# A change to a kernel

A Trainium2 kernel in Tile for eight cores. Each change is traced through the code before it is run; then its result is given, and at the end why.

## The inputs

From the reference program:

~~~python
D_MODEL = 1024
BATCH = 1
SEQ = 512
DEPTH = 1
CHUNK = 64
EPS = 1e-6
ATT_HEADS = 16
ATT_KV_HEADS = 2
HEAD_DIM = 64
ATT_GROUP = ATT_HEADS // ATT_KV_HEADS
ATT_WIDTH = ATT_HEADS * HEAD_DIM
KV_WIDTH = ATT_KV_HEADS * HEAD_DIM
WINDOW = 128
WINDOW_CHUNKS = WINDOW // CHUNK
KEY_BLOCK = (WINDOW_CHUNKS + 1) * CHUNK
ROPE_DIM = HEAD_DIM // 4
ROPE_THETA = 500000.0
SG_BLOCK = 128
SG_GROUPS = 8
SG_WIDTH = 1024
SG_GROUP_WIDTH = SG_WIDTH // SG_GROUPS
N_BRANCHES = 2
IN_SIZES = [ATT_WIDTH, KV_WIDTH, KV_WIDTH, ATT_WIDTH,
            SG_WIDTH, SG_WIDTH, SG_WIDTH,
            N_BRANCHES * D_MODEL]
IN_WIDTH = int(sum(IN_SIZES))
IN_SPLITS = [int(s) for s in np.cumsum(IN_SIZES)[:-1]]
N_META = 16
D_MIX = D_MODEL
D_POOL = D_MIX // 4
POOL_WINDOWS = (2, 4, 8, 16)
POOL_GROUPS = len(POOL_WINDOWS)
POOL_GW = D_POOL // POOL_GROUPS
D_CONV = D_MIX // 4
CONV_K = 31
D_RNN = D_MIX - D_POOL - D_CONV
RG_HEADS = 8
RG_HD = D_RNN // RG_HEADS
RG_CONV_K = 4
RG_C = 8.0
def setup_float32(seed=0):
    out = dict(first_inputs(seed))
    for name, value in second_inputs(seed + 1).items():
        if name != "x":
            out[name + "_2"] = value
    return out
def setup_float32(seed=0):
    import zlib
    import numpy as np
    out = dict(_drawn_inputs(seed))
    spreads = {}
    factors = {'b_merge': 23.925,
     'att_sinks': 48.332,
     'sg_ln_g': 8.0,
     'sg_ln_b': 40.453,
     'convb_dw_b_2': 5.869,
     'convb_ln_g_2': 3.67,
     'convb_ln_b_2': 8.0,
     'rg_b_a_2': 62.499,
     'rg_b_x_2': 42.084,
     'sg_b': 3.02}
    for name, (base, spread) in spreads.items():
        noise = np.random.default_rng([zlib.crc32(name.encode()), seed]).standard_normal(out[name].shape)
        drawn = base * np.exp(spread * noise) if base else spread * noise
        out[name] = __import__('jax').numpy.asarray(drawn.astype(out[name].dtype))
    for name, factor in factors.items():
        out[name] = (out[name] * factor).astype(out[name].dtype)
    return out
def setup_inputs():
    return {k: jnp.asarray(v).astype(jnp.bfloat16) for k, v in setup_float32(0).items()}
~~~

## The kernel

This version passes the check below. Parts that the changes do not touch are left out, as marked.

~~~python
import numpy as np
import ml_dtypes
from concourse import mybir, bass
A = mybir.AluOpType
AF = mybir.ActivationFunctionType
AX = mybir.AxisListType
bf = mybir.dt.bfloat16
f32 = mybir.dt.float32
EPS = 1e-6
SH = ("core_a", "core_b", "hbm")
NB = 2
TB = 512 // NB
# ... lines 13 to 53 left out
def kernel(tc, ins, outs):
# ... lines 55 to 64 left out
    ve, sc, gp, pe = nc.vector, nc.scalar, nc.gpsimd, nc.tensor
    with tc.sbuf_pool(name="sb", bufs=1) as P, tc.sbuf_pool(name="wk", bufs=2) as W, tc.psum_pool(name="psm", bufs=3) as PM, \
            tc.psum_pool(name="pss", bufs=2) as PS, tc.psum_pool(name="pst", bufs=1) as PT, tc.psum_pool(name="psg", bufs=1) as PG, tc.psum_pool(name="psw", bufs=1) as PC:
        TEMPS = ("tza", "tzs", "szs", "gu", "qb", "qt", "qr", "kb", "kt", "kr", "y1", "y2", "sq", "sqt", "a2", "ib", "mu",
                 "aa", "th", "tri", "xc", "bgr", "bt", "bv", "csq", "cg", "c2", "ct", "gg", "tb", "zc", "relu", "jk", "rd",
                 "hid", "xn", "mix", "vn", "x2", "h4", "pay", "out", "ag", "sg", "y")
        SHARE = {"wdn": "hT", "mj": "junk", "pay70": "wq", "pay71": "wkk", "pay72": "wza", "pay73": "wzs", "outp0": "wga", "outp1": "wgs"}
# ... lines 72 to 82 left out
        def mmps():
            return PM.tile([128, 512], f32, name="mm")
        def msps():
            return PS.tile([128, 512], f32, name="ms")
        dma = nc.sync.dma_start
        xta = T([128, 4, 1024], bf, "xt")
        xt = [xta[:, t, :] for t in range(4)]
# ... lines 90 to 96 left out
        dma(out=xt[0], in_=x_d[0:128, :])
        dma(out=cst[:, 0:320], in_=bfc_d[:, 0:320])
        dma(out=rowa[:], in_=ins["norm_g"][0].rearrange("(k p) -> k p", p=128))
        for t in range(1, 4):
            dma(out=xt[t], in_=x_d[t * 128:(t + 1) * 128, :])
# ... lines 102 to 114 left out
        rows = T([48, 128], bf, "rows")
        rowb = T([8, 128], bf, "rowb")
        gp.memset(rowb[:], 0.0)
        gp.memset(rows[:], 0.0)
# ... lines 119 to 150 left out
        wof = T([128, 4, 128], bf, "wof")
        wo2 = T([128, 8, 128], bf, "wo2")
        gfb = T([128, 128], bf, "gfb")
        def load_mid():
            dma(out=meta[:], in_=ins["meta_tokens_2"][:, :])
            dma(out=rows[8:16, :], in_=ins["mix_norm_g_2"][0].rearrange("(k p) -> k p", p=128))
            dma(out=rows[17:18, :], in_=ins["mix_norm_g_2"][:, bass.ds(pid * 128, 128)])
            dma(out=rows[18:19, :], in_=ins["final_g"][:].unsqueeze(0))
            dma(out=rows[19:20, :], in_=ins["mlp_norm_g_2"][:, :])
            for c0 in (0, 64):
                dma(out=rows[34:35, c0:c0 + 64], in_=ins["rg_conv_b_2"][:, :])
            dma(out=rows[35:36, 0:64], in_=ins["rg_b_a_2"][:, :])
            dma(out=rows[35:36, 64:128], in_=ins["rg_b_x_2"][:, :])
            dma(out=rows[36:37, 0:64], in_=ins["rg_lambda_2"][:, :])
            dma(out=rows[37:41, 64:128], in_=ins["rg_conv_w_2"][0])
            dma(out=rows[41:42, 32:64], in_=ins["convb_dw_b_2"][:, :])
            dma(out=rows[42:43, 32:64], in_=ins["convb_ln_g_2"][:, :])
            dma(out=rows[43:44, 32:64], in_=ins["convb_ln_b_2"][:, :])
            dma(out=rows[44:46, :], in_=ins["pool_scale_2"][0].rearrange("(k p) -> k p", p=128))
# ... lines 170 to 172 left out
            dma(out=wof[:], in_=wo2_d[0:512, :].rearrange("(k p) n -> p k n", p=128))
            dma(out=wo2[64:128, :, :], in_=wo2_d[512:1024, :].rearrange("(k p) n -> p k n", p=64))
# ... lines 175 to 185 left out
        late = dict(wo=wo, wo2=wo2)
# ... lines 187 to 202 left out
        hT = T([128, 8, 512], bf, "hT")
        dmy = T([128, 2], f32, "dmy")
        ve.memset(dmy[:], 0.0)
        def table(func, gate):
            sc.activation(dmy[0:1, 1:2], gate, func, scale=0.0)
        table(AF.Gelu, dmy[0:1, 0:1])
# ... lines 209 to 226 left out
        def mkcols(src, n, name):
            t = T([128, n], f32, name)
            tp = PT.tile([128, 1024], bf, name="tp")
            pe.transpose(tp[:, 0:n], src[:], identb[0:n, 0:n])
            ve.tensor_copy(t[:], tp[:, 0:n])
            return t
        K = {}
        def C(i, n=1, lo=0, hi=128):
            return K["cols"][lo:hi, i:i + n]
        def prep_bias():
            colb = mkcols(rowb, 8, "colb")
# ... lines 238 to 249 left out
            q.a2a(cc, "w2", 0, w2s[:])
            late["wi2"] = q.buf("w2", 0)
        onec = T([128, 1], bf, "onec")
        ve.memset(onec[:], 1.0)
        onrow = T([1, 128], f32, "onrow")
        ve.memset(onrow[:], 1.0)
        def prep_sg1():
            wT = T([128, 128], bf, "sgwT")
            tp = PT.tile([128, 1024], bf, name="tp")
            pe.transpose(tp[:, 0:128], sgw[:], identb)
            ve.tensor_copy(wT[:], tp[:, 0:128])
            gp.memset(wT[64:128, 0:64], 0.0)
            br = T([1, 128], f32, "brow")
            gp.tensor_copy(br[:], sgr[0:1, :])
            bs = T([1, 128], f32, "bsrow")
            gp.tensor_copy(bs[:], sgbr[:])
            return wT, br, bs
        def prep_sg2(sg1):
            ps = msps()
            pe.matmul(ps[0:1, 0:128], onec[:], sg1[0][:], start=True, stop=True)
            wi = T([1, 128], f32, "wirow")
            ve.tensor_copy(wi[:], ps[0:1, 0:128])
            return wi
        def prep_sg3(sg1, wi):
            wT, br, bs = sg1
            ps2 = msps()
            pe.matmul(ps2[:, 0:128], br[:], wi[:], start=True, stop=False)
            pe.matmul(ps2[:, 0:128], onrow[:], bs[:], start=False, stop=True)
            rc = T([128, 128], f32, "rconst")
            ve.tensor_scalar(rc[:], ps2[:, 0:128], 0.5, None, A.mult)
            return wT, rc
        def prep_rg():
            lam = C(36, lo=0, hi=64)
            t = T([64, 6], f32, "rgt")
            ve.tensor_scalar(t[:, 0:1], lam, -1.0, None, A.mult)
            ve.tensor_tensor(t[:, 1:2], lam, t[:, 0:1], A.max)
            sc.activation(t[:, 2:3], t[:, 1:2], AF.Exp, scale=-1.0)
            return t
        def prep_rg_l(t):
            sc.activation(t[:, 3:4], t[:, 2:3], AF.Ln, bias=1.0)
        def rg_sq(b):
            s = S[b]
            m0, N, p0, q0 = geo(b)
            s["c2"] = T([64, TB], bf, f"c2{b}")
            sc.activation(s["c2"][:], cxh[0:64, 3 + q0:3 + q0 + TB], AF.Square, scale=0.044715 ** 0.5)
        def rg_c2(b):
            s = S[b]
            m0, N, p0, q0 = geo(b)
            ve.scalar_tensor_tensor(s["c2"][:], s["c2"][:], 1.0, cxh[0:64, 3 + q0:3 + q0 + TB], A.add, A.mult)
        def rg_ct(b):
            s = S[b]
            s["ct"] = T([64, TB], bf, f"ct{b}")
            sc.activation(s["ct"][:], s["c2"][:], AF.Tanh, scale=0.7978845608028654)
        def prep_rg_b(t):
            ve.scalar_tensor_tensor(t[:, 4:5], t[:, 0:1], 0.0, t[:, 3:4], A.max, A.add)
            o = T([64, 2], f32, "rgsp")
            ve.tensor_scalar(o[:, 0:1], t[:, 4:5], -4.0, None, A.mult)
            ve.tensor_scalar(o[:, 1:2], t[:, 4:5], 4.0, None, A.mult)
            return o
        acc = T([128, 4], f32, "acc")
        rst = T([128, 8], f32, "rst")
        junk = T([128, 1024], bf, "junk")
        S = [dict() for _ in range(NB)]
        NCH = TB // 64
        lnst = T([128, 4, 6], f32, "lnst")
        vgs = [T([128, 128], f32, f"vgt{t}") for t in range(4)]
        gu = T([128, 512], bf, "guall")
        def square(t):
            sc.activation(junk[:], xt[t], AF.Square, accum_out=acc[:, t:t + 1])
        def rstd_a(t):
            ve.tensor_scalar(rst[:, t:t + 1], acc[:, t:t + 1], 1.0 / 1024, EPS, A.mult, A.add)
            powm(rst[:, 4 + t:5 + t], rst[:, t:t + 1])
        def rstd_b(t):
# ... lines 323 to 345 stand in the diff
        def A_st(t):
            ve.bn_stats(lnst[:, t, :], vgs[t][:])
        def A_u(h):
            if h == 0:
                K["pu"] = PC.tile([128, 512], f32, name="pcv")
            sl = slice(h * 256, (h + 1) * 256)
            for k in range(8):
                pe.matmul(K["pu"][:, sl], wu_[:, k, :], hT[:, k, sl], start=k == 0, stop=k == 7)
        def A_u_ev():
            sc.activation(gu[:], K["pu"][:], AF.Gelu)
        def proj(w):
            ps = mmps()
            for k in range(8):
                pe.matmul(ps[:], w[:, k, :], hT[:, k, :], start=k == 0, stop=k == 7)
            return ps
        def rope_cp(ps, b, name):
            qb = K[name, b] = T([128, TB], bf, f"{name}b{b}")
            sc.copy(qb[:], ps[:, b * TB:(b + 1) * TB])
        def rope(ps, b, name):
            sl = slice(b * TB, (b + 1) * TB)
            if (name, b) not in K:
                rope_cp(ps, b, name)
            qb = K[name, b]
            ps2 = msps()
            pe.matmul(ps2[:, 0:TB], rotm, qb[:], start=True, stop=True)
            t1 = T([128, TB], bf, f"{name}t{b}")
            t2 = T([128, TB], bf, f"{name}r{b}")
            ve.tensor_tensor(t1[:], qb[:], ropec[:, sl], A.mult)
            ve.tensor_tensor(t2[:], ps2[:, 0:TB], ropes[:, sl], A.mult)
            return t1, t2
        def rope_q(ps, b):
            t1, t2 = rope(ps, b, "q")
            for j in range(2):
                pr = slice(64 * j, 64 * j + 64)
                ve.tensor_tensor(qbd[pr, b * NCH:(b + 1) * NCH, 64 * j:64 * j + 64],
                                 t1[pr, :].rearrange("p (c n) -> p c n", n=64),
                                 t2[pr, :].rearrange("p (c n) -> p c n", n=64), A.add)
        def rope_k(ps, b):
            t1, t2 = rope(ps, b, "k")
            ve.tensor_tensor(kk[:, b * TB:(b + 1) * TB], t1[:], t2[:], A.add)
        def A_v():
            ps = K["pv"] = msps()
            for t in range(4):
                for k in range(8):
                    pe.matmul(ps[:, t * 64:(t + 1) * 64], hT[:, k, t * 128:(t + 1) * 128], wvv[:, k, 0:64],
                              start=k == 0, stop=k == 7)
        def A_v_ev():
            ps = K["pv"]
            sc.copy(vpad[:, :, 64:128], ps[:, 0:256].rearrange("p (t c) -> p t c", c=64))
        def gate_za_mm(lo=0, hi=8):
            if lo == 0:
                K["pza"] = mmps()
            for k in range(lo, hi):
                pe.matmul(K["pza"][:], wza[:, k, :], hT[:, k, :], start=k == 0, stop=k == 7)
        def gate_za_ev():
            K["tza"] = T([128, 512], bf, "tzaa")
            sc.activation(K["tza"][:], K["pza"][:], AF.Tanh, scale=0.5)
            K["sza"] = T([128, 512], bf, "szaa")
        def gate_za_mul(b):
            sl = slice(b * TB, (b + 1) * TB)
            ve.scalar_tensor_tensor(K["sza"][:, sl], K["tza"][:, sl], 1.0, K["pza"][:, sl], A.add, A.mult)
        def gate_zs_mm():
            K["pzs"] = proj(wzs)
        def gate_zs_ev():
            K["tzs"] = T([128, 512], bf, "tzsa")
            sc.activation(K["tzs"][:], K["pzs"][:], AF.Tanh, scale=0.5)
            K["szs"] = T([128, 512], bf, "szsa")
            K["su"] = T([128, 512], bf, "sua")
        def gate_zs_mul(b):
            sl = slice(b * TB, (b + 1) * TB)
            ve.scalar_tensor_tensor(K["szs"][:, sl], K["tzs"][:, sl], 1.0, K["pzs"][:, sl], A.add, A.mult)
        def gate_su(b):
            sl = slice(b * TB, (b + 1) * TB)
            ve.tensor_tensor(K["su"][:, sl], gu[:, sl], K["szs"][:, sl], A.mult)
        def gate_mm(nm, b):
            w = wga if nm == "tga" else wgs
            ps = K["p" + nm, b] = mmps()
            for k in range(8):
                pe.matmul(ps[:, 0:TB], w[:, k, :], hT[:, k, b * TB:(b + 1) * TB], start=k == 0, stop=k == 7)
        def gate_ev(nm, b):
            j = 0 if nm == "tga" else 1
            S[b][nm] = T([128, TB], bf, f"{nm}a_{b}")
            sc.activation(S[b][nm][:], K["p" + nm, b][:, 0:TB], AF.Tanh, scale=0.5, bias=K["bmh"][:, j:j + 1])
        def warm(src, n, mm=False):
            w = src.shape[-1]
            if src is zt:
                w = 512
            wt = mmps() if mm else PT.tile([128, 512], f32, name="wrm", tag="tp")
            for _ in range(n):
                pe.matmul(wt[:, 0:w], src[:, 0:128], src[:, 0:w], start=True, stop=True)
        M = [dict() for _ in range(4)]
        def at_s(m, pool):
            ps = pool.tile([128, 512], f32, name={id(PG): "pg", id(PC): "pcv", id(PM): "mm"}[id(pool)])
# ... lines 439 to 455 left out
        def at_exp(m):
            ps, wid, mx = M[m]["ps"], M[m]["wid"], M[m]["mx"]
            dn = M[m]["dn"] = T([128, 6], f32, f"dn{m}")
            for par in range(2):
                n = 2 * m + par
                c0 = (64 if par else 0) if m > 0 else 128
                sc.activation(pt[:, n, c0:c0 + wid[par]], ps[:, par * 256:par * 256 + wid[par]], AF.Exp,
                              bias=mx[:, 2 + par:3 + par], scale=0.125, accum_out=dn[:, par:par + 1])
# ... lines 464 to 472 left out
        def at_tp(m):
            kts = (0, 1) if m > 0 else (1,)
            tp = M[m]["tp"] = PG.tile([128, 1024], bf, name="tpg", tag="pg") if m % 2 else PT.tile([128, 1024], bf, name="tp")
# ... lines 476 to 479 left out
        def at_ev(m):
            tp = M[m]["tp"]
            pT = M[m]["pT"] = T([128, 512], bf, f"pT{m}")
            if m > 0:
                sc.copy(pT[:], tp[:, 0:512])
            else:
                tv = tp[:, 0:512].rearrange("p (a b) -> p a b", a=2)[:, :, 128:256]
                sc.copy(pT[:].rearrange("p (a b) -> p a b", a=2)[:, :, 128:256], tv)
        def at_o(m):
            b = m // 2
            mi = m % 2
            if mi == 0:
                S[b]["op"] = msps()
# ... lines 493 to 527 left out
        def sg_mm(b, wT):
            z = S[b]["z"] = msps()
# ... lines 530 to 539 left out
        def C_mm(b, q, nm):
            s = S[b]
            w = wso if nm == "sg" else wao
            ps = s["p" + nm] = mmps()
# ... lines 544 to 557 left out
        def prep_D():
            ve.memset(og[:, 0:1], 1.0)
            ve.tensor_tensor(og[:, 1:2], C(18), C(18), A.mult)
            ve.tensor_tensor(gm[:], C(18), C(17), A.mult)
            xoT = T([128, 512], f32, "xoT")
            tp = PT.tile([128, 1024], bf, name="tp")
            for t in range(4):
                pe.transpose(tp[:, t * 128:(t + 1) * 128], xo[:, t, :], identb)
            sc.copy(xoT[:], tp[:, 0:512])
            return xoT
        def D_a(b, cc, q, xoT):
            wo = late["wo"]
            s = S[b]
            ps = mmps()
# ... lines 572 to 575 left out
            ve.scalar_tensor_tensor(x2[:], ps[:, 0:TB], 0.5, xoT[:, b * TB:(b + 1) * TB], A.mult, A.add)
            sq = T([128, TB], bf, f"sq{b}")
            sc.activation(sq[:], x2[:], AF.Square)
            pay = T([128, TB], bf, f"pay3{b}")
            s["x2"] = x2
            ve.tensor_scalar(pay[:], x2[:], gm[:, 0:1], None, A.mult)
            q.send(cc, "x2", b, pay[:])
            s["sq2"] = sq
        def D_b(b, cc, q):
            s = S[b]
            sq = s["sq2"]
            st = msps()
            for i in range(TT):
                pe.matmul(st[:, 2 * i:2 * i + 2], sq[:, i * 128:(i + 1) * 128], og[:], start=True, stop=True)
            pst = T([128, 2 * TT], f32, f"pst{b}")
            ve.tensor_copy(pst[:], st[:, 0:2 * TT])
            s["pst"] = pst
            q.send(cc, "st2", b, pst[:])
        def prep_cof():
            tp = PT.tile([128, 1024], bf, name="tp")
            pe.transpose(tp[:, 0:16], cof[:], identb[0:16, 0:16])
            cofc = T([128, 16], bf, "cofc")
            for lo in range(0, 128, 32):
                ve.tensor_scalar(cofc[lo:lo + 32, :], tp[lo:lo + 32, 0:16], 0.5 if lo % 64 else 1.0, None, A.mult)
            return cofc
        def prep_E(cofc):
            cw = T([128, 16, 64], bf, "cw")
            gp.tensor_tensor(cw[:], i64.unsqueeze(1).to_broadcast([128, 16, 64]), cofc[:].unsqueeze(2).to_broadcast([128, 16, 64]),
                             A.mult)
            return dict(cw=cw)
        def prep_E2(E):
            dg = E["dg"] = T([128, 4, 128], bf, "dg")
            cr = T([128, 4], bf, "cr")
            ve.tensor_copy(cr[:], C(37, 4))
            ve.tensor_tensor(dg[:].rearrange("p k (h c) -> p k h c", h=2),
                             identb[:, 64:128].unsqueeze(1).unsqueeze(1).to_broadcast([128, 4, 2, 64]),
                             cr[:].unsqueeze(2).unsqueeze(3).to_broadcast([128, 4, 2, 64]), A.mult)
            E["bax"] = T([128, 1], f32, "bax")
            ve.tensor_scalar(E["bax"][:], C(35), 0.5, None, A.mult)
        def prep_meta():
            mj = T([16, 1024], bf, "mj")
            ma = T([16, 4], f32, "ma")
            sc.activation(mj[:], meta[:], AF.Square, accum_out=ma[:, 0:1])
            return ma
        def prep_meta_a(ma):
            ve.tensor_scalar(ma[:, 1:2], ma[:, 0:1], 1.0 / 1024, EPS, A.mult, A.add)
            powm(ma[:, 2:3], ma[:, 1:2])
            return ma
        def prep_meta_b(ma):
            tp = PT.tile([128, 1024], bf, name="tp")
            for k in range(8):
                pe.transpose(tp[:, k * 16:(k + 1) * 16], meta[:, k * 128:(k + 1) * 128], identb[0:16, 0:16])
            g0 = q.full("x2", 0)
            ve.tensor_tensor(g0[:, :, 0:NM], tp[:, 0:128].rearrange("p (k n) -> p k n", k=8),
                             C(8, 8).unsqueeze(2).to_broadcast([128, 8, NM]), A.mult)
            ps = msps()
            pe.matmul(ps[:, 0:16], ma[:, 2:3].to_broadcast([16, 128]), eye[0:16, 0:16], start=True, stop=True)
            row0 = T([128, NM + TB], f32, "row0")
            ve.tensor_copy(row0[:, 0:NM], ps[:, 0:16])
            return row0
        def prep_Gw():
            for kt in range(2):
                ve.tensor_scalar(wof[:, kt, :], wof[:, kt, :], C(44 + kt), None, A.mult)
        def prep_G():
            tp = PT.tile([128, 1024], bf, name="tp")
            pbT = T([128, 2, 128], bf, "pbT")
            cpT = T([128, 2, 256], bf, "cpT")
            for kt in range(2):
                pe.transpose(tp[:, kt * 128:(kt + 1) * 128], pbd[:, kt, :], identb)
            for ct in range(2):
                for dt in range(2):
                    o = 256 + dt * 256 + ct * 128
                    pe.transpose(tp[:, o:o + 128], cpw[:, ct, dt * 128:(dt + 1) * 128], identb)
            sc.copy(pbT[:].rearrange("p a b -> p (a b)"), tp[:, 0:256])
            sc.copy(cpT[:].rearrange("p a b -> p (a b)"), tp[:, 256:768])
# ... lines 651 to 674 stand in the diff
        def projB(b, q):
            wi2 = late["wi2"]
            s = S[b]
            g = q.full("x2", b)
            m0, N, p0, q0 = geo(b)
            s["psb"] = mmps()
            s["psB"] = s["psb"][:, 0:N]
            for k in range(8):
                pe.matmul(s["psB"][0:96, :], wi2[:, k, 128:224], g[:, k, 0:N], start=k == 0, stop=k == 7)
        def projA(b, q):
            wi2 = late["wi2"]
            s = S[b]
            g = q.full("x2", b)
            m0, N, p0, q0 = geo(b)
            s["psA"] = s["psb"][:, 256:256 + N] if b > 0 else mmps()[:, 0:N]
            for k in range(8):
                pe.matmul(s["psA"], wi2[:, k, 0:128], g[:, k, 0:N], start=k == 0, stop=k == 7)
        def norm_a(b, q):
            s = S[b]
            red = T([128, 2 * TT], f32, f"red{b}")
            ve.tensor_reduce(red[:], q.buf("st2", b).rearrange("p r c -> p c r"), AX.X, A.add)
            s["red"] = red
            rv = red[:].rearrange("p (i c) -> p c i", c=2)
            rb = T([128, 3 * TT], f32, f"rb{b}")
            s["rb"] = rb
            ve.tensor_scalar(rb[:, 0:TT], rv[:, 0, :], EPS / 1024, EPS * EPS, A.mult, A.add)
            ve.scalar_tensor_tensor(rb[:, TT:2 * TT], rv[:, 1, :], 1.0 / 1024, rb[:, 0:TT], A.mult, A.add)
            powm(rb[:, 2 * TT:], rb[:, TT:2 * TT])
        def norm_b(b, E):
            s = S[b]
            m0, N, p0, q0 = geo(b)
            rb = s["rb"]
            pr = msps()
            for i in range(TT):
                pe.matmul(pr[:, i * 128:(i + 1) * 128], rb[:, 2 * TT + i:2 * TT + i + 1].to_broadcast([128, 128]), eye[:],
                          start=True, stop=True)
            s["row"] = E["row0"] if b == 0 else T([128, TB], f32, f"row{b}")
            ve.tensor_copy(s["row"][:, m0:N], pr[:, 0:TB])
        def norm_c(b):
            s = S[b]
            m0, N, p0, q0 = geo(b)
            c0 = 30 + p0
            ve.tensor_tensor(pu[0:96, c0:c0 + N], s["psB"][0:96, :], s["row"][0:96, 0:N], A.mult)
        def norm_bt(b):
            s = S[b]
            m0, N, p0, q0 = geo(b)
            c0 = 30 + p0
            s["bt"] = T([64, N], bf, f"bt{b}")
            sc.activation(s["bt"][32:64, :], pu[64:96, c0:c0 + N], AF.Tanh, scale=0.5)
        def norm_d(b):
            s = S[b]
            m0, N, p0, q0 = geo(b)
            ve.tensor_tensor(cxh[:, 3 + p0:3 + p0 + N], s["psA"], s["row"][:, 0:N], A.mult)
        def norm_e(b):
            s = S[b]
            m0, N, p0, q0 = geo(b)
            c0 = 30 + p0
            ve.scalar_tensor_tensor(pu[32:64, c0:c0 + N], s["bt"][32:64, :], 1.0, pu[32:64, c0:c0 + N], A.add, A.mult)
            ve.tensor_copy(pu[64:128, c0 - 1:c0 - 1 + N], pu[0:64, c0:c0 + N])
        def rg_conv(b, E, rg):
            s = S[b]
            m0, N, p0, q0 = geo(b)
            pc = msps()
            for k in range(4):
                pe.matmul(pc[:, 0:N], E["dg"][:, k, :], cxh[:, p0 + k:p0 + k + N], start=k == 0, stop=k == 3)
            s["xc"] = T([128, N], bf, f"xc{b}")
            ve.tensor_scalar(s["xc"][:], pc[:, 0:N], C(34), None, A.add)
        def rg_gate(b, E, rg):
            s = S[b]
            m0, N, p0, q0 = geo(b)
            pg = PG.tile([128, 512], f32, name="pg")
            pe.matmul(pg[:, 0:N], wax[:], s["xc"][0:64, :], start=True, stop=True)
            tri = T([128, N], f32, f"tri{b}")
            sc.activation(tri[:], pg[:, 0:N], AF.Tanh, scale=0.5, bias=E["bax"][:, 0:1])
            s["aa"] = T([64, N], f32, f"aa{b}")
            s["th"] = T([64, N], f32, f"th{b}")
            s["tri"] = tri
            sc.activation(s["aa"][:], tri[0:64, :], AF.Exp, scale=rg[:, 0:1], bias=rg[:, 0:1])
            sc.activation(s["th"][:], tri[0:64, :], AF.Tanh, scale=rg[:, 1:2], bias=rg[:, 1:2])
        def conv_mm(b, E, lo=0, hi=16):
            s = S[b]
            m0, N, p0, q0 = geo(b)
            if lo == 0:
                s["pcv"] = PC.tile([128, 512], f32, name="pcv")
            pcv = s["pcv"]
            for j in range(lo, hi):
                kp = 128 if j < 15 else 64
                pe.matmul(pcv[0:64, 0:TB], E["cw"][0:kp, j, :], pu[0:kp, q0 + 2 * j:q0 + 2 * j + TB], start=j == 0, stop=j == 15)
        def conv_ev(b):
            s = S[b]
            pcv = s["pcv"]
# ... lines 766 to 768 left out
            sc.activation(s["csq"][cs_, :], pcv[cs_, 0:TB], AF.Square, bias=C(41, lo=32, hi=64))
            sc.activation(s["cv"][cs_, :], pcv[cs_, 0:TB], AF.Identity, bias=C(41, lo=32, hi=64))
        def conv_st(b, cc, q):
            s = S[b]
            st = msps()
# ... lines 774 to 780 left out
        def pool_ev(b):
            s = S[b]
            sc.copy(s["pay4"][0:32, :], s["pcv"][0:32, 0:TB])
        def rg_a(b):
# ... lines 785 to 788 left out
            ve.scalar_tensor_tensor(a2[:], a2[:], 1.0, s["th"][:], A.add, A.mult)
# ... lines 790 to 797 left out
        def rg_mu(b):
# ... lines 799 to 801 left out
            sc.activation(s["mu"][:], s["a2"][:], AF.Sqrt, scale=0.0625)
# ... lines 803 to 833 left out
        def prep_F():
            ve.tensor_scalar(lnh[cs_, :], C(42, 2, 32, 64), 0.5, None, A.mult)
# ... lines 836 to 855 left out
        def ln_b(b, j):
# ... lines 857 to 861 left out
            pr = msps()
# ... lines 863 to 872 left out
        def ln_t(b):
# ... lines 874 to 876 left out
            sc.activation(tb[cs_, :], cv, AF.Tanh, scale=lnh[cs_, 0:1], bias=lnh[cs_, 1:2])
# ... lines 878 to 882 left out
        def G_a(b, cc, q):
            wo2 = late["wo2"]
            s = S[b]
            ps = mmps()
            g = q.buf("mix", b)
            for r in range(8):
                pe.matmul(ps[:, 0:TB], wo2[:, r, :], g[:, r, :], start=r == 0, stop=r == 7)
# ... lines 890 to 896 left out
        def G_b(b, cc, q):
            s = S[b]
            st = msps()
# ... lines 900 to 904 left out
            tp = msps()
# ... lines 906 to 908 left out
            sc.copy(s["x3t"][:], tp[:, 0:TB])
        def H_up(b, q, ms):
# ... lines 911 to 915 left out
            for m in ms:
                ps = mmps()
# ... lines 918 to 927 left out
        def H_dn(b, i, cc, q):
# ... lines 929 to 933 left out
            for n0, nw, on_act in ((0, 4, True), (4, 2, False), (6, 2, True)) if last else ((0, 4, True), (4, 4, False)):
                ps = mmps()
# ... lines 936 to 939 left out
                src = ps[:, 0:nw * 128].rearrange("p (a b) -> p a b", a=nw)
                if on_act:
                    sc.activation(o, src, AF.Copy, scale=red[:, 2 * TT + i:2 * TT + i + 1])
                else:
                    ve.tensor_scalar(o, src, red[:, 2 * TT + i:2 * TT + i + 1], None, A.mult)
            q.a2a(cc, "dn", b * TT + i, pay[:])
        def I_(t, cc, q):
# ... lines 947 to 949 left out
            ps = msps()
# ... lines 951 to 957 left out
            ve.tensor_tensor(pay[:, 0:128], h4[:], gfb[:], A.mult)
            q.send(cc, "fin", t, pay[:])
        def J_(t, cc, q):
            g = q.buf("fin", t)
            red = T([128, 3], f32, f"redf{t}")
            ve.tensor_reduce(red[:, 0:1], g[:, :, 128:130].bitcast(f32).rearrange("p r c -> p c r"), AX.X, A.add)
            sc.activation(red[:, 1:2], red[:, 0:1], AF.Sqrt, scale=1.0 / 1024, bias=epsc[:, 0:1])
            ve.reciprocal(red[:, 2:3], red[:, 1:2])
            o = T([128, 8, 128], bf, f"outp{t % 2}")
            nh = 2
            for h in range(nh):
                k = 8 // nh
                ve.tensor_scalar(o[:, h * k:h * k + k, :], g[:, h * k:h * k + k, 0:128], red[:, 2:3], None, A.mult)
                eng = nc.scalar if t == 3 and h == 1 else nc.sync
                eng.dma_start(out=outs[0][0, t * 128:(t + 1) * 128, h * k * 128:(h + 1) * k * 128],
                              in_=o[:, h * k:h * k + k, :].rearrange("p a b -> p (a b)"))
        class X:
            def __init__(self):
                self.bufs = {}
                self.off = {}
                self.idx = {}
                self.tiles = []
            def store(self, name, w, dt):
                t = T([128, 8, w], dt, name)
                self.tiles.append(t)
                return t
            def make(self, name, b, t, lo, w):
                self.bufs[name, b] = (t, lo, w)
                self.idx[name, b] = len(self.idx)
            def buf(self, name, b):
                t, lo, w = self.bufs[name, b]
                return t[:, :, lo:lo + w]
            def full(self, name, b):
                t, lo, w = self.bufs[name, b]
                return t[:, :, 0:lo + w]
            def send(self, cc, name, b, src, **kw):
                dst = acq = self.buf(name, b)
                if name == "fin":
                    dst = dst.bitcast(mybir.dt.uint16)
                    src = src.bitcast(mybir.dt.uint16)
                sem = cc.sems[self.idx[name, b]]
                kw = kw or dict(repeat="R p f -> S p R f")
                inc = cc.remote_dma_broadcast_einops(dst, src, remote_sem=sem, **kw)
                cc.wait_inc(sem, inc, acquire=[acq])
            def a2a(self, cc, name, b, src):
                self.send(cc, name, b, src, rearrange="R p S f -> S p R f")
        q = X()
        q.make("ln", 0, q.store("g_ln", 24, f32), 0, 24)
        q.make("w2", 0, q.store("wi2", 224, bf), 0, 224)
        for b in range(NB):
            g1 = q.store(f"gA{b}", TB, bf)
            g2 = q.store(f"gB{b}", TB, bf)
            g3 = q.store(f"gC{b}", TB, bf)
            pre = NM if b == 0 else 0
            g4 = q.store(f"gD{b}", max(pre + TB, TT * 130), bf)
            q.make("sg", b, g1, 0, TB)
            q.make("ag", b, g2, 0, TB)
            q.make("y", b, g3, 0, TB)
            q.make("x2", b, g4, pre, TB)
            q.make("st2", b, q.store(f"gS{b}", 2 * TT, f32), 0, 2 * TT)
            q.make("st3", b, q.store(f"gU{b}", TT, f32), 0, TT)
            q.make("cst", b, q.store(f"gE{b}", 2 * TT, f32), 0, 2 * TT)
            q.make("mix", b, g1, 0, TB)
            q.make("x3", b, g2, 0, TB)
            for i in range(TT):
                q.make("dn", b * TT + i, g3, i * 128, 128)
                q.make("fin", b * TT + i, g4, i * 130, 130)
        with tc.collective(replica_groups=G, shared_outs=[t[:] for t in q.tiles], sems=len(q.idx)) as cc:
            with tc.manual_schedule():
                warm(zt, 10)
                for t in range(4):
                    square(t)
                rstd_a(0)
# ... lines 1031 to 1049 stand in the diff
                prep_bias()
                sg1 = prep_sg1()
                A_u(0)
                rope_q(psq, 0)
                rope_q(psq, 1)
                A_u(1)
                A_u_ev()
                sg2 = prep_sg2(sg1)
                psk = proj(wkk)
                rope_cp(psk, 0, "k")
                rope_cp(psk, 1, "k")
                A_vs(2)
                rope_k(psk, 0)
                A_vs(3)
                rope_k(psk, 1)
                table(AF.Exp, vgs[3][0:1, 0:1])
                at_s(0, PG)
                at_max(0)
                A_st(2)
                A_st(3)
                q.send(cc, "ln", 0, lnst[:].rearrange("p a b -> p (a b)"))
                load_mid()
                w2_pack(cc, q)
                at_s(1, PM)
                at_s(3, PC)
                at_s(2, PM)
                A_v()
                at_max(1)
                at_exp(0)
                A_v_ev()
                at_max(2)
                at_exp(1)
                at_max(3)
                at_exp(2)
                gate_zs_mm()
                at_norm(0)
                ln_stat(q)
                at_tp(0)
                at_ev(0)
                gate_zs_ev()
                at_exp(3)
                at_norm(1)
                gate_za_mm(0, 4)
                sgp = prep_sg3(sg1, sg2)
                at_tp(1)
                at_ev(1)
                gate_zs_mul(0)
                gate_su(0)
                at_norm(2)
                ln_vn()
                ln_vn2(0)
                ln_vn2(1)
                gate_za_mm(4, 8)
                gate_za_ev()
                at_o(0)
                sg_mm(0, sgp[0])
                at_tp(2)
                at_ev(2)
                at_norm(3)
                gate_zs_mul(1)
                gate_su(1)
                at_o(1)
                gate_za_mul(0)
                sg_ev(0, cc, q, sgp[1])
                at_send(0, cc, q)
                gate_mm("tgs", 0)
                at_tp(3)
                at_ev(3)
                sg_mm(1, sgp[0])
                at_o(2)
                gate_ev("tgs", 0)
                gate_mm("tga", 0)
                gate_za_mul(1)
# ... lines 1123 to 1169 stand in the diff
                projB(1, q)
                rg_sq(0)
                norm_e(0)
                norm_a(1, q)
                rg_conv(0, E, rg)
                projA(1, q)
                rg_gate(0, E, rg)
                rg_c2(0)
                norm_b(1, E)
                conv_mm(0, E)
                resid_a(0)
                norm_c(1)
                norm_bt(1)
                norm_d(1)
                rg_sq(1)
                rg_ct(0)
                norm_e(1)
                rg_c2(1)
                conv_ev(0)
                pool_ev(0)
                rg_conv(1, E, rg)
                rg_gate(1, E, rg)
                conv_st(0, cc, q)
                conv_mm(1, E)
                rg_gg(0)
                rg_ct(1)
                rg_a(0)
# ... lines 1197 to 1205 stand in the diff
                ln_a(0, q)
                ln_b(0, 0)
                conv_st(1, cc, q)
                rg_ib(1)
                rg_b(0)
                ln_b(0, 1)
                ln_a(1, q, (0,))
                rg_c(0)
                ln_a(1, q, (1,))
                ln_t(0)
                ln_a(1, q, (2, 3))
                ln_z(0, cc, q)
                ln_a(1, q, (4,))
                warm(zt, 4, True)
                ln_b(1, 0)
                resid_b(0)
                rg_b(1)
                ln_b(1, 1)
                rg_c(1)
                ln_c(1, cc, q)
                table(AF.Sqrt, S[1]["pay4"][32:33, 0:1])
                warm(zt, 1, True)
                G_a(0, cc, q)
                resid_b(1)
                G_b(0, cc, q)
                warm(zt, 4, True)
                G_a(1, cc, q)
                H_up(0, q, (0, 1))
                G_b(1, cc, q)
                H_up(0, q, (2, 3))
                H_red(0, q)
                H_dn(0, 0, cc, q)
                H_dn(0, 1, cc, q)
                H_up(1, q, (0, 1, 2))
                I_(0, cc, q)
                H_up(1, q, (3,))
                I_(1, cc, q)
                H_red(1, q)
                J_(0, cc, q)
                H_dn(1, 0, cc, q)
                H_dn(1, 1, cc, q)
                I_(2, cc, q)
                J_(1, cc, q)
                I_(3, cc, q)
                J_(2, cc, q)
                J_(3, cc, q)
~~~

## The check

Each version is built for the chip and then run in the instruction-level simulator with its race detector on. The run must end, and the outputs must be finite and agree with the reference within bounds. A version can fail by a data race, a semaphore race, a deadlock, NaN or inf, wrong values, a read of memory that it has not written, or a refusal by the build. The simulator fills memory that was never written with NaN and refuses most reads of bytes that still belong to an earlier tile. Tile gives a tile its slot at its first write; tiles of one tag take their slots in the order in which the code first writes them, while other ready work may be reordered; a deadlock over slots is found when the kernel is built.

## Change 1, to the kernel above

~~~diff
--- before.py
+++ after.py
@@ -323,23 +323,24 @@
             rd = T([128, 128], bf, f"rd{t}")
             K["rd", t] = rd
             ve.tensor_scalar(rd[:], identb, rst[:, 4 + t:5 + t], None, A.mult)
-        def transp(t):
+        def transp_mm(t, h):
+            ps = K["tr", t, h] = mmps()
+            for k in range(4):
+                kk_ = h * 4 + k
+                pe.matmul(ps[:, k * 128:(k + 1) * 128], xt[t][:, kk_ * 128:(kk_ + 1) * 128], K["rd", t][:], start=True, stop=True)
+        def transp_ev(t, h):
             gB = K["gcol"][:].unsqueeze(2).to_broadcast([128, 8, 128])
-            for h in range(2):
-                ps = mmps()
-                for k in range(4):
-                    kk_ = h * 4 + k
-                    pe.matmul(ps[:, k * 128:(k + 1) * 128], xt[t][:, kk_ * 128:(kk_ + 1) * 128], K["rd", t][:], start=True, stop=True)
-                n = 4 if (h == 0 or t < 2) else (2 if t == 3 else 0)
-                if n:
-                    ve.tensor_tensor(hT[:, h * 4:h * 4 + n, t * 128:(t + 1) * 128],
-                                     ps[:, 0:n * 128].rearrange("p (k n) -> p k n", k=n), gB[:, h * 4:h * 4 + n, :], A.mult)
-                for k in range(n, 4):
-                    kk_ = h * 4 + k
-                    sc.activation(hT[:, kk_, t * 128:(t + 1) * 128], ps[:, k * 128:(k + 1) * 128], AF.Copy,
-                                  scale=K["gcol"][:, kk_:kk_ + 1])
+            ps = K["tr", t, h]
+            n = 4 if (h == 0 or t < 2) else (2 if t == 3 else 0)
+            if n:
+                ve.tensor_tensor(hT[:, h * 4:h * 4 + n, t * 128:(t + 1) * 128],
+                                 ps[:, 0:n * 128].rearrange("p (k n) -> p k n", k=n), gB[:, h * 4:h * 4 + n, :], A.mult)
+            for k in range(n, 4):
+                kk_ = h * 4 + k
+                sc.activation(hT[:, kk_, t * 128:(t + 1) * 128], ps[:, k * 128:(k + 1) * 128], AF.Copy,
+                              scale=K["gcol"][:, kk_:kk_ + 1])
         def A_vs(t):
-            ps = mmps()
+            ps = msps() if t < 2 else mmps()
             for k in range(8):
                 pe.matmul(ps[:, 0:128], hT[:, k, t * 128:(t + 1) * 128], wvv[:, k, 64:192], start=k == 0, stop=k == 7)
             sc.activation(vgs[t][:], ps[:, 0:128], AF.Gelu)
@@ -651,24 +652,20 @@
             return pbT, cpT
         def prep_G_b(half, pbT, cpT):
             wo2 = late["wo2"]
-            if True:
-                ps = msps()
-                for rr in range(4):
-                    r = half * 4 + rr
-                    pe.matmul(ps[0:32, rr * 128:(rr + 1) * 128], pbT[:, r // 4, (r % 4) * 32:(r % 4) * 32 + 32], wof[:, r // 4, :],
-                              start=True, stop=True)
-                (sc.copy if half else ve.tensor_copy)(wo2[0:32, half * 4:half * 4 + 4, :], ps[0:32, :].rearrange("p (a b) -> p a b", a=4))
-                ps = msps()
-                for rr in range(4):
-                    r = half * 4 + rr
-                    for dt in range(2):
-                        pe.matmul(ps[0:32, rr * 128:(rr + 1) * 128], cpT[:, dt, r * 32:r * 32 + 32], wof[:, 2 + dt, :],
-                                  start=dt == 0, stop=dt == 1)
-                src = ps[0:32, :].rearrange("p (a b) -> p a b", a=4)
-                if half:
-                    sc.activation(wo2[32:64, half * 4:half * 4 + 4, :], src, AF.Copy, scale=0.5)
-                else:
-                    ve.tensor_scalar(wo2[32:64, half * 4:half * 4 + 4, :], src, 0.5, None, A.mult)
+            ps = PC.tile([128, 512], f32, name="pcv")
+            for rr in range(4):
+                r = half * 4 + rr
+                pe.matmul(ps[0:32, rr * 128:(rr + 1) * 128], pbT[:, r // 4, (r % 4) * 32:(r % 4) * 32 + 32], wof[:, r // 4, :],
+                          start=True, stop=True)
+            sc.copy(wo2[0:32, half * 4:half * 4 + 4, :], ps[0:32, :].rearrange("p (a b) -> p a b", a=4))
+            ps = PG.tile([128, 512], f32, name="pg")
+            for rr in range(4):
+                r = half * 4 + rr
+                for dt in range(2):
+                    pe.matmul(ps[0:32, rr * 128:(rr + 1) * 128], cpT[:, dt, r * 32:r * 32 + 32], wof[:, 2 + dt, :],
+                              start=dt == 0, stop=dt == 1)
+            sc.activation(wo2[32:64, half * 4:half * 4 + 4, :], ps[0:32, :].rearrange("p (a b) -> p a b", a=4), AF.Copy,
+                          scale=0.5)
         def geo(b):
             m0 = NM if b == 0 else 0
             return m0, TB + m0, (0 if b == 0 else NM + b * TB), NM + b * TB
@@ -1031,19 +1028,31 @@
                 rstd_b(0)
                 K["gcol"] = mkcols(rowa, 8, "gcol")
                 rstd_a(1)
-                transp(0)
+                transp_mm(0, 0)
+                transp_mm(0, 1)
                 warm(zt, 2)
+                transp_ev(0, 0)
                 rstd_b(1)
                 rstd_a(2)
-                transp(1)
-                A_vs(0)
-                A_st(0)
+                transp_mm(1, 0)
+                transp_ev(0, 1)
+                transp_mm(1, 1)
+                transp_ev(1, 0)
                 rstd_b(2)
                 rstd_a(3)
-                transp(2)
+                transp_mm(2, 0)
+                transp_ev(1, 1)
+                transp_mm(2, 1)
+                A_vs(0)
+                transp_ev(2, 0)
                 rstd_b(3)
-                transp(3)
+                transp_ev(2, 1)
+                transp_mm(3, 0)
+                transp_ev(3, 0)
+                transp_mm(3, 1)
+                transp_ev(3, 1)
                 A_vs(1)
+                A_st(0)
                 A_st(1)
                 dup_k()
                 psq = proj(wq)
@@ -1123,47 +1132,47 @@
                 at_o(3)
                 sg_ev(1, cc, q, sgp[1])
                 at_send(1, cc, q)
+                K["cols"] = mkcols(rows, 48, "cols")
                 gate_ev("tga", 0)
                 gate_mm("tgs", 1)
                 gate_ev("tgs", 1)
                 C_mm(0, q, "sg")
+                xoT = prep_D()
                 C_ev(0, "sg", 1)
                 C_mm(0, q, "ag")
                 C_ev(0, "ag", 2)
                 C_y(0, cc, q)
+                prep_F()
+                prep_Gw()
+                rgt = prep_rg()
                 gate_mm("tga", 1)
                 gate_ev("tga", 1)
                 C_mm(1, q, "sg")
-                K["cols"] = mkcols(rows, 48, "cols")
-                xoT = prep_D()
-                prep_F()
-                prep_Gw()
                 ma = prep_meta()
-                rgt = prep_rg()
                 C_ev(1, "sg", 1)
                 C_mm(1, q, "ag")
                 C_ev(1, "ag", 2)
                 C_y(1, cc, q)
+                pg = prep_G()
                 D_a(0, cc, q, xoT)
-                pg = prep_G()
                 prep_meta_a(ma)
+                cofc = prep_cof()
+                E = prep_E(cofc)
                 D_b(0, cc, q)
                 prep_rg_l(rgt)
                 table(AF.Exp, rgt[0:1, 3:4])
-                cofc = prep_cof()
-                E = prep_E(cofc)
-                prep_G_b(0, *pg)
                 prep_E2(E)
                 D_a(1, cc, q, xoT)
+                prep_G_b(0, *pg)
+                projB(0, q)
                 E["row0"] = prep_meta_b(ma)
-                prep_G_b(1, *pg)
-                projB(0, q)
                 norm_a(0, q)
                 D_b(1, cc, q)
                 load_late(S[1]["pst"][0:1, 0:4])
                 rg = prep_rg_b(rgt)
                 norm_b(0, E)
                 projA(0, q)
+                prep_G_b(1, *pg)
                 norm_c(0)
                 norm_bt(0)
                 norm_d(0)
@@ -1197,9 +1206,9 @@
                 rg_a(1)
                 resid_a(1)
                 rg_gg(1)
-                table(AF.Sqrt, S[1]["th"][0:1, 0:1])
                 conv_ev(1)
                 pool_ev(1)
+                table(AF.Sqrt, S[1]["th"][0:1, 0:1])
                 rg_mu(0)
                 rg_mu(1)
                 table(AF.Exp, S[1]["mu"][0:1, 0:1])
~~~

### Trace

1. The diff, hunk by hunk.
 - `transp` splits into `transp_mm(t, h)` (PE into an `mm` PSUM tile kept in `K["tr", t, h]`) and `transp_ev(t, h)` (VectorE/ScalarE into `hT`). `A_vs` takes an `ms` tile for t < 2.
 - `prep_G_b` moves from two `ms` tiles to one `pcv` tile (PC, one buffer) and one `pg` tile (PG, one buffer). Both evacuations go to ScalarE.
 - The opening schedule interleaves the sixteen transpose calls, and `A_vs(0)` and `A_st(0)` move.
 - The middle schedule moves `mkcols(rows…)`, `prep_D`, `prep_F`, `prep_Gw`, `prep_rg`, `prep_G`, `prep_cof`, `prep_E` and `prep_G_b` (both halves), and puts `projB(0, q)` ahead of `E["row0"] = prep_meta_b(ma)`.
 - The tail moves `table(AF.Sqrt, …)` behind `conv_ev(1)` and `pool_ev(1)`.

2. Do the three `mm` slots suffice for the interleaved transposes? The first writes come in this order: (0,0), (0,1), (1,0), (1,1), (2,0), (2,1), (3,0), (3,1). Tile 4, (1,1), needs tile 1 free, and `transp_ev(0, 0)` is already issued. Tile 5, (2,0), needs tile 2, and `transp_ev(0, 1)` precedes it. Tile 6, (2,1), needs tile 3, and `transp_ev(1, 0)` precedes it. Tile 7, (3,0), needs tile 4, freed by `transp_ev(1, 1)`. Tile 8, (3,1), needs tile 5, freed by `transp_ev(2, 0)`. `psq = proj(wq)` needs tile 6, freed by `transp_ev(2, 1)`. Each release is issued before the allocation that needs it, so no cycle forms here.

3. Operands of those calls. `K["rd", t]` is written in `rstd_b(t)`: `rstd_b(1)` stands before `transp_mm(1, 0)`, `rstd_b(2)` before `transp_mm(2, 0)`, `rstd_b(3)` before `transp_mm(3, 0)`. If `rd` rotates over two slots (the body of `T` is left out), `rd2` needs both halves of `transp_mm(0, …)` issued, and `rd3` both halves of `transp_mm(1, …)`; they are. `K["gcol"]` is set before the first `transp_ev`.

4. Does `A_vs(0)` read a complete `hT`? It reads `hT[:, k, 0:128]` for k = 0 to 7. `transp_ev(0, 0)` writes k 0–3 and `transp_ev(0, 1)` writes k 4–7, both earlier. `A_vs(1)` comes after `transp_ev(1, 1)`. For t = 2, h = 1, n is 0 and four ScalarE copies cover k 4–7; for t = 3, h = 1, n is 2 and ScalarE writes k 6 and 7. Coverage is unchanged. The two `ms` tiles of `A_vs(0)` and `A_vs(1)` are read by their Gelus before the first rope takes an `ms` tile.

5. `prep_G_b` and the one-buffer pools. The `pcv` order is: `K["pu"]` (read by `A_u_ev`), `at_s(3, PC)` (read through `at_exp(3)`), half 0, half 1, `conv_mm(0)`, `conv_mm(1)`. The `pg` order is: `at_s(0)`, `at_tp(1)`, `at_tp(3)`, half 0, half 1, `rg_gate(0)`, `rg_gate(1)`. `at_ev(3)` empties the last attention tile before half 0, and half 0's ScalarE reads stand before half 1. `conv_mm(0, E)` and `rg_gate(0, E, rg)` come after half 1. The slots close.

6. Accumulation inside `prep_G_b`. Four column groups share one bank and quadrant; each ends (`stop=dt == 1`) before the next starts. By the Trainium skill's PSUM page a `first_mm` clears bits over the bank but not data, so finished columns keep their values. ScalarE may read PSUM, and the output goes to `wo2` in SBUF.

7. The moved `mkcols(rows, 48, "cols")`. The printed writes of `rows` are the memset and `load_mid()`, issued well before. Its `tp` slot was last held by `at_tp(2)`, emptied by `at_ev(2)`. `prep_D`, `prep_F`, `prep_Gw` and `prep_rg` all follow the assignment of `K["cols"]`. `prep_Gw` needs `wof`, loaded in `load_mid`, and precedes both halves of `prep_G_b`. `prep_G` precedes half 0 and `prep_E` precedes `prep_E2`. The chain of `tp` users (`prep_D`, `prep_G`, `prep_cof`, `prep_meta_b`) evacuates each tile before the next takes it.

8. `projB(0, q)` now precedes `prep_meta_b(ma)`. Which bytes does it read? `g = q.full("x2", b)` returns `t[:, :, 0:lo + w]`. For b = 0, `q.make("x2", b, g4, pre, TB)` has `pre = NM`, so `lo` is 16 (the meta tokens: `g0[:, :, 0:NM]` takes `tp[:, 0:128]` as eight blocks of 16) and `w` is 256. `geo(0)` gives N = TB + m0 = 272. The matmul `pe.matmul(s["psB"][0:96, :], wi2[:, k, 128:224], g[:, k, 0:N], …)` thus reads columns 0 to 271 of `gD0` for each k.

9. Who writes columns 0–15 of `gD0`? `q.send(cc, "x2", 0, …)` targets `buf("x2", 0)`, which is `t[:, :, 16:272]`. The `fin` sends share `g4` from column 0, but they are issued in `I_`, at the end. `store` only creates the tile. The one printed write before is `ve.tensor_tensor(g0[:, :, 0:NM], tp[:, 0:128]…)` in `prep_meta_b`, which now follows `projB(0, q)`. In the old order it came first, so the matmul waited for it.

10. Could dependency tracking repair that order? It follows program order: a write issued after the read becomes a write-after-read, so the VectorE write waits for the matmul. No data race results, but the matmul has no producer for those 16 columns. All eight k trips read never-written bytes, on every schedule.

11. Where would it go? Columns 0–15 of `psB` hold the product of that fill. `norm_c(0)` multiplies them by `row[0:96, 0:N]` into `pu[0:96, 30:302]`; `conv_mm(0)` then reads `pu` from column `q0` = 16, a range that takes in columns 30–45. NaN would follow, but the unwritten read is the first event. `projA(0, q)` still comes after `prep_meta_b` and reads written columns.

12. Remaining places. `psb` for b = 0 lives until `norm_c(0)`; only `projA(0)` takes another `mm` tile meanwhile. `table(AF.Sqrt, S[1]["th"]…)` reads `th`, written in `rg_gate(1)`, long before. Both are clean.

13. Weighing. The transposes, PSUM slots and other moved preparations close. The one fault is certain: `projB(0, q)` will consume the 16 meta columns of `gD0` before anything writes them. The forecast is a failure by a read of unwritten memory, with NaN as its consequence.

Verdict before the run: it reads memory that it has not written, or goes out of bounds (chance of passing: 3 in 100).

### Result

The version read memory that it had not written, or went out of bounds.

~~~text
concourse.bass_interp.WorkerFailure: Worker process crashed during simulation: 1 (exit code 1), 3 (exit code 1), 4 (exit code 1), 5 (exit code 1), 8 (exit code 1)
Worker 1 raised RuntimeError: Attempt to read data for sbuf tensor gD0_226 (id: 70) accessed memory that's partially uninitialized
(The other workers' errors are in this exception's `raised`, and on stderr.)
~~~

## Trying a fix

Steps 8 to 10 found this fault. The tensor gD0_226 of the message is the `gD0` tile; "partially uninitialized" fits columns 0 to 15, which `projB(0, q)` reads through `g[:, k, 0:N]` before `prep_meta_b(ma)` writes `g0[:, :, 0:NM]`. A repair must put that write first.

~~~diff
--- before.py
+++ after.py
@@ -1165,6 +1165,6 @@
                 D_a(1, cc, q, xoT)
                 prep_G_b(0, *pg)
+                E["row0"] = prep_meta_b(ma)
                 projB(0, q)
-                E["row0"] = prep_meta_b(ma)
                 norm_a(0, q)
                 D_b(1, cc, q)
~~~

With `prep_meta_b(ma)` first, columns 0 to 15 are written and the send supplies 16 to 271, so `projB(0, q)` reads only written bytes. The swap adds no tile: `tp` is free after `prep_cof`, and `psb` still precedes the `mm` tile of `projA(0, q)`. The other moves of the change stay. The remaining risk is a second fault in left-out lines, such as a late load or a slot order, hidden by the first; it weighs little. Chance of passing: 88 in 100.

The patched version passed the check.

The pass confirms that writing the 16 meta columns of `gD0` before `projB(0, q)` is enough for this check; the patched version was not run on a chip. The patch cures the fault by swapping two calls back to their old relative order. `projB(0, q)` needs only the write of `g0[:, :, 0:NM]`; the matmul and copy for `row0` come ahead of it as well, because they stand in the same function. It gives up the issue of `projB(0, q)` ahead of `prep_meta_b(ma)`. The printed lines show no other place to mend, and no run tested the other hunks alone.

## Why change 1 failed

The rule that decides the case comes from the code and from Tile's tracking in program order: a read waits for writes issued earlier, and a write issued later waits for the read instead. Before the change, `prep_meta_b` stood ahead of `projB(0, q)` and protected it. A chip would be harmed (not run): leftover bytes would enter `psB`, and through `norm_c` and `pu` would reach `conv_mm`.

The trace in hindsight. Steps 8 to 10 decided it, and they hold: the width of `full("x2", 0)`, the one writer of its first columns before the `fin` sends, and program order. Recounted, 16 + 256 = 272, and the end of `pu[0:96, 30:302]` in step 11 is 30 + 272. The eight transpose tiles over three `mm` slots also recount as step 2 gives them.

The pass of the patched version, which keeps the transposes, the `PC` and `PG` tiles and the other moved preparations, bears out steps 2 to 7 and 12 for the simulator only. Step 3 hedged on the unprinted body of `T`, and step 8 took `NM` as 16 from the sixteen-column blocks, which `N_META = 16` supports. The message names the tensor but not the matmul; the code gives the reader.

To carry over. When calls are reordered around a read of a buffer, list the writer of every column it reads and confirm each is issued first; this matters most where several producers fill the buffer. Tile makes a read wait only for writes that program order puts ahead of it.
